# A change to a kernel

A Trainium2 kernel in raw Bass. Each change is traced through the code before it is run; then its result is given, and at the end why.

## The inputs

From the reference program:

~~~python
D_MODEL = 1024
BATCH = 1
SEQ = 512
DEPTH = 1
CTX_LEN = 256
GRID_W = 64
NORM_EPS = 1e-6
A_GROUPS = 8
A_WIDTH = 1024
A_GW = A_WIDTH // A_GROUPS
A_CHUNK = 128
B_HEADS = 8
B_HEAD_DIM = 128
B_WIDTH = B_HEADS * B_HEAD_DIM
B_CHUNK = 64
SHORT_CONV = 3
D_FF = 2816
FFN_CONV = 3
OFF_K = 0
OFF_V = OFF_K + B_WIDTH
OFF_BA = OFF_V + B_WIDTH
OFF_Q = OFF_BA + 4 * B_HEADS
OFF_Z = OFF_Q + B_WIDTH
OFF_U = OFF_Z + B_WIDTH
OFF_AV = OFF_U + A_WIDTH
OFF_GA = OFF_AV + A_WIDTH
OFF_GB = OFF_GA + D_MODEL
IN_COLS = OFF_GB + D_MODEL
STATE_COLS = OFF_Q
_first_inputs = first_inputs
_narrow_inputs = first_inputs
DEPTH_2 = 2
HEAD_DIM = 64
NA_HEADS = 8
NA_WIDTH = NA_HEADS * HEAD_DIM
WIN_R = 8
WIN_C = 16
GQA_Q_HEADS = 8
GQA_KV_HEADS = 2
GQA_GROUP = GQA_Q_HEADS // GQA_KV_HEADS
GQA_WIDTH = GQA_Q_HEADS * HEAD_DIM
GQA_KV_WIDTH = GQA_KV_HEADS * HEAD_DIM
Q_BLOCK = 128
ROPE_THETA = 10000.0
ROT_AXIS = HEAD_DIM // 2
EPS = 1e-6
KV_COLS = 2 * NA_WIDTH + 2 * GQA_KV_WIDTH
def setup_inputs(seed=0):
    out = dict(first_inputs(seed))
    for name, value in second_inputs(seed + 1).items():
        if name != "x":
            out[name + "_2"] = value
    return out
def setup_inputs(seed=0):
    import zlib
    import numpy as np
    out = dict(_drawn_inputs(seed))
    spreads = {}
    factors = {'ctx_2': 8.0,
     'b_ada_2': 8.0,
     'norm_g_2': 8.0,
     'q_norm_a_2': 8.0,
     'k_norm_a_2': 8.0,
     'q_norm_b_2': 8.0,
     'k_norm_b_2': 8.0,
     'rpb_2': 8.0}
    for name, (base, spread) in spreads.items():
        noise = np.random.default_rng([zlib.crc32(name.encode()), seed]).standard_normal(out[name].shape)
        drawn = base * np.exp(spread * noise) if base else spread * noise
        out[name] = jnp.asarray(drawn.astype(out[name].dtype))
    for name, factor in factors.items():
        out[name] = (out[name] * factor).astype(out[name].dtype)
    return out
~~~

## The kernel

This version passes the check below. Parts that the changes do not touch are left out, as marked.

~~~python
from contextlib import ExitStack
import concourse.bass as bass
import numpy as np
from concourse import mybir
F32 = mybir.dt.float32
ACT = mybir.ActivationFunctionType
ALU = mybir.AluOpType
AX_X = mybir.AxisListType.X
P = 128
D = 1024
KT = D // P
SEQ, CTX = 512, 256
# ... lines 13 to 15 left out
HEADS = 8
# ... lines 17 to 33 left out
FREE = 1
# ... lines 35 to 43 left out
T_VA = T_HEAD + 4 * HEADS
T_U = T_VA + 8
T_MERGE = T_U + 8
T_OUT = T_MERGE + 32
T_UP = T_OUT + 8
T_DOWN = T_UP + 2 * FT
T_B2 = T_DOWN + 24
L_VA, L_QK, L_BQK, L_VB, L_Z, L_MERGE, L_OUT, L_ALL = 0, 4, 12, 17, 18, 26, 50, 58
# ... lines 52 to 58 stand in the diff
N_Z, N_MERGE, N_OUT2, N_LAYER = 0, 4, 20, 29
QK_PAIRS, QK_FIRST = (6, 4), (0, 4)
def pair_at(l, stage):
    return N_MIX + N_UP + N_DOWN + N_LAYER * l + QK_PAIRS[l] + stage
def qk_at(l, p):
    return pair_at(l, p - QK_PAIRS[l])
def down_at(p, c):
    return N_MIX + N_UP + 3 * p + c
MOD_RING = 4
# ... lines 68 to 88 left out
def build(nc, a_stream, a_vecs, a_ident, a_con1, a_con2, a_x, a_ctx, a_ctx2, a_wba, a_lnrows, a_ws, a_bs, a_bias,
          a_mods, a_conds, a_out):
    ctx = ExitStack()
    with ctx:
        arena = ctx.enter_context(nc.sbuf_tensor("arena", [P, 53000], F32))
        psum = ctx.enter_context(nc.psum_tensor("psum", [P, 8, 512], F32))
        gc_rows = nc.dram_tensor("gc_rows", (2 * HEADS, TOK), F32).ap()
        sems = {}
        def s(name):
            if name not in sems:
                sems[name] = ctx.enter_context(nc.semaphore(name))
            return sems[name]
# ... lines 101 to 120 left out
        ones = keep.take(P)
        ring = keep.take(RING, SLOT)
        X = keep.take(KT, TOK)
        H = keep.take(KT, TOK)
# ... lines 125 to 134 left out
        OB = b1.take(HEADS, SEQ)
        U = b1.take(8, SEQ)
# ... lines 137 to 164 left out
        S = hp.take(2, 6, P)
# ... lines 166 to 171 left out
        first_sq = arena[:, S_AT:S_AT + 2 * TOK].rearrange("p (a b) -> p a b", a=2)
        pre_rows = flat2(ktok)[:, 0:SEQ]
        ba_rows = flat2(vtok)
# ... lines 175 to 180 stand in the diff
        vst = mp.take(5, XC)
        vsq = mp.take(D)
# ... lines 183 to 188 stand in the diff
        xp = Region(xp_at, 53000)
        mring = xp.take(MOD_RING, D)
# ... lines 191 to 197 left out
        HT = fp.take(4, 4, HALF)
        WS = fp.take(4, 4 * P)
# ... lines 200 to 208 left out
        OBm = [v.rearrange("p (k c) -> p k c", k=4)
               for v in (*(joins[:, D * n:D * n + D] for n in range(3)), lnrows[:, 0, :])]
        plain_sum = xp.take(SEQ)
        thirds = [*(arena[:, cf_at + n * 3 * HALF:cf_at + (n + 1) * 3 * HALF] for n in range(2)),
                  joins[:, 8 * HALF:11 * HALF], rest]
        GT = [[HT[:, n] for n in range(4)],
              [H[:, 4 * j:4 * j + 4, HALF * c:HALF * c + HALF] for j in range(2) for c in range(2)],
              [thirds[n].rearrange("p (k c) -> p k c", k=3) for n in (0, 1, 2, 3)]]
        plain_root = sqb[:, 0, 0:SEQ]
# ... lines 218 to 236 left out
        WS2 = late.take(4, 4 * P)
# ... lines 238 to 241 left out
        MG2 = arena[:, MG2_AT:MG2_AT + KT * TOK].rearrange("p (a b) -> p a b", a=KT)
# ... lines 243 to 311 left out
        def down_rows(c):
            return G[:, 8 * c:8 * c + 2 * DOWN_K[c]]
        def sums_of(v, kt, w):
            return [v[:, n * kt * w:(n + 1) * kt * w].rearrange("p (k c) -> p k c", k=kt) for n in range(4)]
        def quarters(v, kt, w):
            return [[v[:, kt * j:kt * j + kt, w * c:w * c + w] for c in range(2)] for j in range(2)]
# ... lines 318 to 330 left out
        def weights(pe, t, i=None, per=0):
            if i is None:
                pe.wait_ge(s(f"ring{t % RING}"), 16 * (t // RING + 1))
            else:
                pe.wait_ge(s(f"ring{t % RING}"), 16 * (t // RING + 1) + (16 * per // RING) * i)
            return ring[:, t % RING, :]
        @block.tensor
        def _(pe):
            def mm(out, lhsT, rhs, start=True, stop=True):
                return pe.matmul(out, lhsT, rhs, start=start, stop=stop, skip_group_check=True)
            def product(t, rhs, bank, ctx_bank=None, i=None, per=0, kt=KT, k0=0, first=True, last=True,
                        ready=None):
                w = weights(pe, t, i, per)
                for k in range(kt):
                    if ready is not None:
                        pe.wait_ge(s(ready[0]), ready[1] + k + 1)
                    wk = w[:, k * P:(k + 1) * P]
                    m = mm(psum[:, bank, 0:SEQ], wk, rhs[:, k0 + k, 0:SEQ], first and k == 0, last and k == kt - 1)
                    if ctx_bank is not None:
                        m = mm(psum[:, ctx_bank, 0:CTX], wk, rhs[:, k0 + k, SEQ:TOK], k == 0, k == kt - 1)
                m.then_inc(s("used"), 1)
# ... lines 352 to 378 left out
            def seven_products(n, banks, w1, w2, sums, kt, b, bt, input_sums, before=None, ready=None, second=None):
                x, y, z = banks
                a11, a12 = w1[:, 0:kt * P], w1[:, kt * P:2 * kt * P]
                part(x, a11, b[0][0], kt, True, False, ready).then_inc(s("seven"), 1)
                if before is not None:
                    before()
                    pe.wait_ge(s("join"), 3 * n - 1)
                pe.wait_ge(s(input_sums[0]), input_sums[1])
                pe.wait_ge(s("wsum"), 4 * n + 1)
                part(z, sums[:, 0], bt[0], kt, True, False).then_inc(s("seven"), 1)
                part(y, a12, b[1][0], kt, True, True, None if ready is None else (ready[0], ready[1] + kt))\
                    .then_inc(s("seven"), 1)
                if second is not None:
                    second()
                pe.wait_ge(s("wsum"), 4 * n + 2)
                pe.wait_ge(s("snap"), 3 * n + 1)
                if len(input_sums) == 3:
                    pe.wait_ge(s(input_sums[0]), input_sums[2])
                part(x, sums[:, 1], bt[1], kt, False, False).then_inc(s("seven"), 1)
                pe.wait_ge(s("wsum"), 4 * n + 3)
                pe.wait_ge(s("snap"), 3 * n + 2)
                part(z, sums[:, 3], b[1][1], kt, False, True).then_inc(s("seven"), 1)
                pe.wait_ge(s("wsum"), 4 * n + 4)
                pe.wait_ge(s("snap"), 3 * n + 3)
                part(x, sums[:, 2], bt[2], kt, False, False).then_inc(s("seven"), 1)
# ... lines 404 to 611 left out
            for hf in range(2):
                if hf:
                    pe.wait_ge(s("ob"), HEADS + FREE)
# ... lines 615 to 622 left out
            def latent_gate(g):
                pe.wait_ge(s("mixload"), 16 * 5)
                pe.wait_ge(s("vn"), XC)
                pe.wait_ge(s("va"), 8)
                if g >= 4:
                    pe.wait_ge(s("us"), 2 * (g - 4) + 1)
                for c in range(XC):
# ... lines 630 to 646 stand in the diff
                if 2 <= n < 6:
                    pe.wait_ge(s("u"), 2 * (n - 2) + 2 + 4)
                elif 6 <= n < 10:
# ... lines 650 to 680 stand in the diff
                    for b in range(2):
                        wk = weights(pe, T_UP + b)[:, k * P:(k + 1) * P]
                        m = mm(psum[:, b, halves[h]], wk, H[:, k, halves[h]], k == 0, k == KT - 1)
# ... lines 684 to 687 left out
            def up_pair(n, x, t, i=None, before=True):
                def ended():
# ... lines 690 to 696 stand in the diff
                for j in range(2):
                    up_pair(2 * i + 1 + j, 1 - j, T_UP + 4 + 2 * j, i)
            last_product(N_MIX + N_UP - 1, 4, weights(pe, T_UP + 2 * FT - 1), 4, HTq, 2)
            for p in range(4):
# ... lines 701 to 709 left out
                for c, kt in enumerate(DOWN_K):
# ... lines 711 to 713 left out
                    def add_part(to, w, moving):
                        for k in range(kt):
                            m = mm(at[to], w[:, k * P:(k + 1) * P], moving[:, k, :], to in (1, 3, 6, 7) and not c and not k,
# ... lines 717 to 719 left out
                        pe.wait_ge(s("G"), FT + 2)
                    add_part(1, w1[:, 0:kt * P], Gq[0][0]).then_inc(s("seven"), 1)
# ... lines 722 to 730 stand in the diff
                    add_part(6, WS[:, 1], GT[c][1]).then_inc(s("seven"), 1)
                    add_part(7, WS[:, 2], GT[c][2]).then_inc(s("seven"), 1)
                    if c < 2 or p == 3:
                        if c == 2:
                            pe.wait_ge(s("join"), 3 * down_at(p, 0) + 2)
                        add_part(4, w2[:, kt * P:2 * kt * P], GT[c][3]).then_inc(s("used"), 2)
# ... lines 737 to 831 left out
            for l in range(2):
# ... lines 833 to 844 left out
                for k in range(KT):
                    m = near_values(k, range(XC, CH), NORMED["4c" if l else "2c"])
                    if k == 2:
                        pe.wait_ge(s("sqsum"), SUMS[4] + 1 if l else SUMS[2])
                        mm(psum[:, 0, :], ones, sqb[:, 1, 0:SEQ]).then_inc(s("nsum"), 1)
                m.then_inc(s("out_part"), 1)
# ... lines 851 to 853 left out
                def rotate(r):
                    pe.wait_ge(s("b2_qk"), 13 * l + 8 + r + 1 + FREE)
# ... lines 856 to 859 left out
                def head_sum(n):
                    pe.wait_ge(s("b2_hsq"), 13 * l + n + 1)
                    pe.wait_ge(s("b2_hrn"), 13 * l + n + FREE)
# ... lines 863 to 867 left out
                Hq, HTl = quarters(H, 4, w), sums_of(HT2, 4, w)
                banks = (0, 2, 3), (1, 2, 3)
                pe.wait_ge(s("b2_va"), CH * l + CC)
                if l == 0:
                    pe.wait_ge(s("sq"), PRODUCTS[2] + 2 * KT)
                    mm(psum[:, 0, :], ones, plain_sum).then_inc(s("nsum"), 1)
                for n in range(QK_FIRST[l]):
                    if n == 1:
                        pe.wait_ge(s("b2_va"), CH * l + CH)
                    pe.wait_ge(s("b2_raw"), 13 * l + max(n - 1, 0) + FREE)
                    product(T0 + L_QK + n, H, 2 * (n % 2), 2 * (n % 2) + 1)
                    if n:
                        head_sum(n - 1)
                if l:
                    pe.wait_ge(s("b2_raw"), 13 * l + 4 + FREE)
                def ended(p):
                    t = T0 + L_QK + QK_FIRST[l] + 2 * p + 1
                    last_product(qk_at(l, p), banks[qk_at(l, p) % 2][0], weights(pe, t), 4, HTl, 2)
                for p in range(QK_PAIRS[l]):
                    n, a = qk_at(l, p), QK_FIRST[l] + 2 * p
                    def before():
                        head_sum(a - 2)
                        ended(p - 1)
                    if p >= 2:
                        pe.wait_ge(s("b2_raw"), 13 * l + a - 2 + FREE)
# ... lines 893 to 896 left out
                pe.wait_ge(s("b2_raw"), 13 * l + 10 + FREE)
                pe.wait_ge(s("join"), 3 * n + 2)
# ... lines 899 to 924 left out
                pe.wait_ge(s("b2_raw"), 13 * l + 13 + FREE)
                pe.wait_ge(s("b2_vb"), l + 1)
                pe.wait_ge(s("b2_hrn"), 13 * l + 13 + FREE)
# ... lines 928 to 930 left out
                banks = (0, 2, 3), (1, 2, 3)
                ended = None
                def ends(n, w2, kt, bt, slots, input_sums=None):
                    return lambda: last_product(n, banks[n % 2][0], w2, kt, bt, slots, input_sums)
                for j in range(4):
# ... lines 936 to 938 left out
                    wa, wb = weights(pe, t), weights(pe, t + 1)
                    seven_products(n, banks[n % 2], wa, wb, WS2, 4, Hq, HTl, ("xsum", 4 * l + 4), ended)
                    ended = ends(n, wb, 4, HTl, 2)
                for m in range(4):
                    n, t = pair_at(l, N_MERGE) + 4 * m, T0 + L_MERGE + 6 * m
                    for q in range(2):
                        if m:
                            pe.wait_ge(s("b2_mm"), 20 * l + 5 * (m - 1) + 3 * q + 2 + FREE)
                        else:
                            pe.wait_ge(s("b2_z"), 8 * l + 6 + 2 * q + 4)
                        wa, wb = weights(pe, t + 2 * q), weights(pe, t + 2 * q + 1)
                        seven_products(n + q, banks[(n + q) % 2], wa, wb, WS2, 4, Hq, HTl, ("xsum", 4 * l + 4), ended)
                        ended = ends(n + q, wb, 4, HTl, 2)
                    for g in range(2):
                        pe.wait_ge(s("b2_tg"), 16 * l + 4 * m + 2 * g + 2 + FREE)
                        wo = weights(pe, t + 4 + g)
# ... lines 955 to 961 stand in the diff
                    n, t = pair_at(l, N_OUT2) + j, T0 + L_OUT + 2 * j
                    if j < 2:
                        pe.wait_ge(s("b2_mm"), 20 * l + 15 + 3 * j + 2 + FREE)
# ... lines 965 to 973 stand in the diff
                        if k == 2:
                            ended()
                        wk = w[:, k * P:(k + 1) * P]
                        mm(psum[:, slot2(2)[0], 0:SEQ], wk, MG2[:, k, 0:SEQ], k == 0, k == KT - 1)
                        m = mm(psum[:, slot2(2)[1], 0:CTX], wk, MG2[:, k, SEQ:TOK], k == 0, k == KT - 1)
                    m.then_inc(s("used"), 1)
                    w = weights(pe, T0 + L_OUT + 7)
# ... lines 981 to 983 left out
                    m.then_inc(s("out_part"), 1)
# ... lines 985 to 993 left out
        def _(act):
            for name in (
                "u", "b2_hrn", "b2_tg",
            ):
                act.nop().then_inc(s(name), START.get(name, FREE))
            f = act.activation
            def norm_root(n, parts, eps=vec("eps"), to=rnorm):
                act.preload_act_table_set("natural_log_exp_and_others")
                act.wait_ge(s("nsum"), ROOTS[n])
                for a, b, bank in parts:
                    m = f(to[:, a:b], psum[:, bank, 0:b - a], ACT.Ln, bias=eps, scale=1.0 / D)
                m.then_inc(s("nln"), 1)
                act.wait_ge(s("nln"), ROOTS[n])
                a = parts[0][0]
                f(to[:, a:b], to[:, a:b], ACT.Exp, scale=-0.5).then_inc(s("rnorm"), 1)
# ... lines 1009 to 1153 left out
            def snapshots(n, banks, snaps, w, after=True, ended=None, second=None):
                x, _, z = banks
                if after:
                    act.wait_ge(s("join"), 3 * n - 1)
# ... lines 1158 to 1167 left out
            def mix_ended(n):
                act.wait_ge(s("used"), T_U + 2 * n + 2)
                if n < 4:
                    f(U[:, 2 * n + 1, 0:HALF], psum[:, n % 2, 0:HALF], ACT.Gelu_apprx_tanh).then_inc(s("u"), 1)
# ... lines 1172 to 1178 stand in the diff
                          (lambda: mix_ended(n - 1)) if n else (lambda: row_squares(0)),
                          None if n else (lambda: (row_squares(1), row_squares(2))))
                if n == 0:
                    row_squares(3)
                if n < 4 or 8 <= n < 16:
                    if n < 4:
                        a, b, how, scale, done = U[:, 2 * n], U[:, 2 * n + 1], ACT.Gelu_apprx_tanh, 1.0, "u"
# ... lines 1186 to 1189 left out
                    act.wait_ge(s("join"), 3 * n + 2)
                    f(a, a, how, scale=scale).then_inc(s(done), 1)
                    act.wait_ge(s("join"), 3 * n + 3)
# ... lines 1193 to 1205 left out
            def up_tile(n, x, after=True):
                snapshots(N_MIX + n, (4 + x, 6, 7), snaps1, HALF, after)
                act.wait_ge(s("join"), 3 * (N_MIX + n) + 2)
# ... lines 1209 to 1290 left out
            for l in range(2):
# ... lines 1292 to 1295 left out
                if l:
                    norm_root("4c", ((SEQ, TOK, 1),))
                    norm_shift(NORMED["4c"], ((SEQ, TOK, 1),), adaT[:, 24:32, :])
                    norm_root(4, ((0, SEQ, 0),))
                norm_shift(NORMED[4 if l else 2], ((0, SEQ, 0),), adaT[:, 24 * l:24 * l + 8, :])
                act.preload_act_table_set("natural_log_exp_and_others")
                act.wait_ge(s("out_part"), 2 * l + 2)
                for c in range(XC, CH):
                    f(VAt[:, c, :], psum[:, value_bank(c), :], ACT.Copy).then_inc(s("b2_va"), 1)
                act.wait_ge(s("used"), T0 + L_VA + 4)
                for c in range(XC):
                    f(VAt[:, c, :], psum[:, value_bank(c), :], ACT.Copy).then_inc(s("b2_va"), 1)
                if l == 0:
                    norm_root(3, ((0, SEQ, 0),), to=plain_root)
                def square(j):
                    head_square(l, j, KQ[:, j:j + 1, :] if j < 12 else KB[:, None, :])
                for n in range(QK_FIRST[l]):
                    square(n)
                    if n < QK_FIRST[l] - 1:
                        head_root(l, n)
                banks = (0, 2, 3), (1, 2, 3)
                for p in range(QK_PAIRS[l]):
                    n, a = qk_at(l, p), QK_FIRST[l] + 2 * p
# ... lines 1319 to 1336 left out
                banks = (0, 2, 3), (1, 2, 3)
                ended = None
                for j in range(4):
# ... lines 1340 to 1347 left out
                    def ended(x=banks[n % 2][0], used=T0 + L_Z + 2 * j + 2):
                        act.wait_ge(s("used"), used)
                        f(KA[:, 3, 0:w], psum[:, x, 0:w], ACT.Tanh, scale=0.5).then_inc(s("zt"), 1)
                for m in range(4):
                    n = pair_at(l, N_MERGE) + 4 * m
                    for q in range(2):
# ... lines 1354 to 1358 left out
                        def ended(q=q, x=banks[(n + q) % 2][0], used=T0 + L_MERGE + 6 * m + 2 * q + 2):
                            act.wait_ge(s("used"), used)
                            f(KA[:, 2 * q + 1, 0:w], psum[:, x, 0:w], ACT.Tanh, scale=0.5).then_inc(s("b2_tg"), 1)
                    for g in range(2):
                        snapshots(n + 2 + g, banks[(n + g) % 2], snaps2, w, True, ended)
                        ended = None
# ... lines 1365 to 1368 left out
        def _(dve):
# ... lines 1370 to 1374 left out
            tt, ts, stt = dve.tensor_tensor, dve.tensor_scalar, dve.scalar_tensor_tensor
# ... lines 1376 to 1602 left out
                                dve.tensor_copy(S[:, d, 1, :], psum[:, 2 + 2 * d, P:2 * P]).then_inc(s("S"), 1)
# ... lines 1604 to 1608 left out
            def mod_block(b, dst, conds, i=None, per=0):
                ready = 16 * (b // MOD_RING + 1)
# ... lines 1611 to 1623 left out
            def first_input_sum(v, kt, w, to):
                q = quarters(v, kt, w)
                tt(to[0], q[0][1], q[0][0], ALU.subtract).then_inc(s("hsum"), 1)
            def other_input_sums(v, kt, w, to, done):
                q = quarters(v, kt, w)
                tt(to[2], q[1][1], q[0][1], ALU.subtract).then_inc(s("hsum"), 1)
                dve.wait_ge(s("hsum"), done + 2)
                tt(to[1], to[2], q[0][0], ALU.add).then_inc(s("hsum"), 1)
                dve.wait_ge(s("hsum"), done + 3)
                tt(to[3], q[1][0], to[1], ALU.subtract).then_inc(s("hsum"), 1)
# ... lines 1634 to 1650 left out
            OB4, U4 = quarters(OB, 4, HALF), quarters(U, 4, HALF)
# ... lines 1652 to 1669 left out
            def latent_gate(g):
                gated = (mA, mB)[g % 2]
                dve.wait_ge(s("sp"), g + 1)
                if g >= 2:
                    dve.wait_ge(s("us"), 2 * (g - 2) + 2)
                stt(gated, psum[:, 4 + g % 4, :], 1.0, bsr[:, g, None, :].to_broadcast([P, XC, P]), ALU.mult, ALU.add)\
                    .then_inc(s("us"), 1)
                dve.wait_ge(s("us"), 2 * g + 1)
                dve.wait_ge(s("u"), g + 1 + 4)
                tt(U[:, g, :], U[:, g, :], gated, ALU.mult).then_inc(s("us"), 1)
            def mix_joins(n, a, b, mid=None):
                x = n % 2
                join_first(n, 2, snapsM, a[:, 0:HALF], HALF)
                if mid is not None:
                    mid()
                join_second(n, 3, snapsM, a[:, HALF:SEQ], HALF)
                join_fourth(n, x, snapsM, b[:, HALF:SEQ], HALF)
            def mods(m):
                for b in range(2 * m, 2 * m + 2):
                    mod_block(B_GATE1 + b, lambda x: modf[:, 32 + 2 * b + x:33 + 2 * b + x], ((0, 0),))
            def gate_value(j):
                n = 8 + j
                for h, (t, at) in enumerate(((turn_a, 0), (turn_b, 1))):
                    dve.wait_ge(s("gate_tanh"), 2 * j + h + 1)
                    dve.wait_ge(s("mb"), j + 1 + FREE)
                    v = MG[:, 2 * j + at, :]
                    stt(v, t[n % 2], 1.0, v, ALU.add, ALU.mult).then_inc(s("mb"), 1)
            def values_ended(n):
                dve.wait_ge(s("used"), T_U + 2 * n + 2)
                dve.tensor_copy(MG[:, 2 * (n - 4) + 1, 0:HALF], psum[:, n % 2, 0:HALF]).then_inc(s("mb"), 1)
            def add_mix(n, at, tile, v, lo, hi, value=None):
                g = OB[:, tile, lo:hi]
# ... lines 1702 to 1709 stand in the diff
            dve.wait_ge(s("mixload"), 16 * 5)
            for n in range(4):
                if n == 1:
                    row_norm(0)
                mix_joins(n, U[:, 2 * n], U[:, 2 * n + 1], (lambda: row_norm(1)) if n == 1 else None)
# ... lines 1715 to 1718 left out
            dve.wait_ge(s("hsum"), 4 + 3)
            tt(OBm[3], OB4[1][0], OBm[1], ALU.subtract).then_inc(s("hsum"), 1)
# ... lines 1721 to 1727 left out
            for j in range(4):
# ... lines 1729 to 1731 left out
                elif j >= 2:
                    gate_value(j - 2)
                    dve.wait_ge(s("mb"), 4 + 2 * (j - 1) + FREE)
# ... lines 1735 to 1744 left out
            for j in range(4):
# ... lines 1746 to 1748 left out
                if j >= 2:
                    dve.wait_ge(s("mg"), 2 * (j - 1) + FREE)
                else:
                    dve.wait_ge(s("mb"), 4 + 8 + FREE)
                mix_joins(n, a, b)
                dve.wait_ge(s("gate_tanh"), 8 + 2 * j + 2)
                dve.wait_ge(s("join"), 3 * n + 3)
# ... lines 1756 to 1763 stand in the diff
            ts(gate, modT[:, 16:24, :], 0.5, None, ALU.mult).then_inc(s("gate"), 1)
            dve.wait_ge(s("gate"), 1)
            dve.wait_ge(s("biased"), 2)
# ... lines 1767 to 1778 stand in the diff
                    ALU.mult, ALU.add).then_inc(s("xo"), 1)
                dve.wait_ge(s("xo"), k + 1 + h + 4)
                dve.wait_ge(s("sqsum"), SUMS[1] + h - 1)
                tt(sqb[:, 0, a:b], X[:, k, a:b], X[:, k, a:b], ALU.mult).then_inc(s("sq"), 1)
                dve.wait_ge(s("sq"), KT + h)
                tt(sqb[:, 1, a:b], sqb[:, 1, a:b], sqb[:, 0, a:b], ALU.add).then_inc(s("sqsum"), 1)
            dve.wait_ge(s("out_part"), 1)
            last_half(0)
            norm_scale("1a", ((0, CTX, 0),), range(3))
            dve.wait_ge(s("used"), T_OUT + KT)
# ... lines 1789 to 1791 left out
            def outer_up(n, x, a):
# ... lines 1793 to 1796 left out
                stt(c[:, :, 1:GRID_W], a[:, :, 0:GRID_W - 1], w0, c[:, :, 1:GRID_W], ALU.mult, ALU.add)\
                    .then_inc(s("ft"), 1)
                dve.wait_ge(s("ft"), 2 * n + 1)
                stt(c[:, :, 0:GRID_W - 1], a[:, :, 1:GRID_W], w2, c[:, :, 0:GRID_W - 1], ALU.mult, ALU.add)\
                    .then_inc(s("ft"), 1)
            HTq = [HT[:, n] for n in range(4)]
# ... lines 1803 to 1809 stand in the diff
            tt(G[:, 0, :], gl[:, 0, :], psum[:, 1, :], ALU.mult).then_inc(s("G"), 1)
            for b in range(2):
                mod_block(B_ADA + b, lambda x: adaf[:, 2 * b + x:2 * b + x + 1], ((0, 1), (1, 2)))
            def up_tile(n, x, m, i=None, last=False):
                dve.wait_ge(s("ft"), 2 * n + 2)
                join_first(N_MIX + n, 6, snaps1, up_a[:, 0:HALF], HALF)
                join_second(N_MIX + n, 7, snaps1, up_a[:, HALF:SEQ], HALF)
                dve.wait_ge(s("G"), n + 3)
                join_fourth(N_MIX + n, 4 + x, snaps1, up_b, HALF)
# ... lines 1819 to 1825 stand in the diff
                dve.wait_ge(s("used"), T_UP + 2 * n + 4)
                tt(G[:, bass.ds(n + 1, 1), 0:HALF], gl[:, x:x + 1, 0:HALF], psum[:, 4 + x:5 + x, 0:HALF], ALU.mult)\
# ... lines 1828 to 1839 left out
            def late_mod(b):
# ... lines 1841 to 1847 stand in the diff
            dve.wait_ge(s("G"), FT + 2)
# ... lines 1849 to 1859 left out
            for p in range(4):
# ... lines 1861 to 1865 left out
                tt(down_a[:, 0:HALF], psum[:, d, HALF:SEQ], snap_d, ALU.add).then_inc(s("join"), 1)
                dve.wait_ge(s("seven"), 6 * n + 5)
                tt(u2, psum[:, d + 2, 0:HALF], snap_d, ALU.add).then_inc(s("join"), 1)
                dve.wait_ge(s("join"), done + 2)
                tt(u4, psum[:, d + 1, HALF:SEQ], u2, ALU.add).then_inc(s("join"), 1)
                dve.wait_ge(s("join"), done + 3)
                tt(down_a[:, HALF:SEQ], psum[:, d + 1, 0:HALF], u4, ALU.add).then_inc(s("join"), 1)
                dve.wait_ge(s("seven"), 6 * n + 6)
                tt(u3, psum[:, d + 3, 0:HALF], u2, ALU.add).then_inc(s("join"), 1)
                dve.wait_ge(s("join"), done + 5)
                tt(down_b[:, HALF:SEQ], psum[:, d + 1, HALF:SEQ], u3, ALU.add).then_inc(s("join"), 1)
# ... lines 1877 to 1967 left out
            for l in range(2):
# ... lines 1969 to 1979 left out
                banks = (0, 2, 3), (1, 2, 3)
# ... lines 1981 to 1992 left out
                def ended(p):
# ... lines 1994 to 2026 left out
                banks = (0, 2, 3), (1, 2, 3)
                ended = None
# ... lines 2029 to 2031 left out
                for j in range(4):
# ... lines 2033 to 2045 left out
                    def ended(j=j, x=x):
                        dve.wait_ge(s("zt"), 8 * l + 2 * j + 2)
                        stt(KA[:, 3, w:2 * w], KA[:, 3, w:2 * w], 1.0, KA[:, 1, w:2 * w], ALU.add, ALU.mult)
                        stt(KA[:, 3, 0:w], KA[:, 3, 0:w], 1.0, psum[:, x, 0:w], ALU.add, ALU.mult).then_inc(s("zs"), 1)
                        dve.wait_ge(s("zs"), 8 * l + 2 * j + 2)
                        tt(ATT[:, 2 * j + 1, 0:2 * w], ATT[:, 2 * j + 1, 0:2 * w], KA[:, 3, 0:2 * w], ALU.mult)\
                            .then_inc(s("b2_z"), 1)
                def att_sums(g):
# ... lines 2054 to 2060 stand in the diff
                    done = 20 * l + 5 * m + FREE
                    for q in range(2):
                        x, y, z = banks[(n + q) % 2]
                        run(ended)
                        ended = None
# ... lines 2066 to 2068 left out
                        else:
                            dve.wait_ge(s("b2_mg"), 8 * l + 2 * (m - 1) + q + 1 + FREE)
# ... lines 2071 to 2079 left out
                    dve.wait_ge(s("b2_tg"), 16 * l + 4 * m + 4 + FREE)
                    dve.wait_ge(s("join"), 3 * (n + 2) + 2)
                    stt(m0[:, 0:2 * w], a0[:, 0:2 * w], 1.0, m0[:, 0:2 * w], ALU.add, ALU.mult).then_inc(s("b2_mm"), 1)
                    dve.wait_ge(s("join"), 3 * (n + 2) + 3)
                    stt(m1[:, w:2 * w], a1[:, w:2 * w], 1.0, m1[:, w:2 * w], ALU.add, ALU.mult)
                    dve.wait_ge(s("used"), T0 + L_MERGE + 6 * m + 5)
                    stt(m1[:, 0:w], a1[:, 0:w], 1.0, psum[:, x, 0:w], ALU.add, ALU.mult).then_inc(s("b2_mm"), 1)
# ... lines 2087 to 2095 left out
                    dve.wait_ge(s("join"), 3 * (n + 3) + 2)
                    stt(b0[:, 0:2 * w], b0[:, 0:2 * w], 1.0, t0[:, 0:2 * w], ALU.add, ALU.mult).then_inc(s("b2_mm"), 1)
                    dve.wait_ge(s("b2_mm"), done + 3)
                    tt(m0[:, 0:2 * w], m0[:, 0:2 * w], b0[:, 0:2 * w], ALU.add).then_inc(s("b2_mg"), 1)
                    dve.wait_ge(s("join"), 3 * (n + 3) + 3)
                    stt(b1[:, w:2 * w], b1[:, w:2 * w], 1.0, t1[:, w:2 * w], ALU.add, ALU.mult).then_inc(s("b2_mm"), 1)
                    dve.wait_ge(s("b2_mm"), done + 4)
                    tt(m1[:, w:2 * w], m1[:, w:2 * w], b1[:, w:2 * w], ALU.add).then_inc(s("merged"), 1)
                    def ended(m=m, x=x, done=done, m1=m1, b1=b1):
                        dve.wait_ge(s("used"), T0 + L_MERGE + 6 * m + 6)
# ... lines 2106 to 2112 stand in the diff
                run(ended)
                dve.wait_ge(s("hsum"), sums + 2)
                tt(Mt[1], Mt[2], Mq[0][0], ALU.add).then_inc(s("hsum"), 1)
                dve.wait_ge(s("hsum"), sums + 3)
                dve.wait_ge(s("b2_mg"), 8 * l + 8 + FREE)
                tt(Mt[3], Mq[1][0], Mt[1], ALU.subtract).then_inc(s("hsum"), 1)
# ... lines 2119 to 2129 left out
                def last_squares(n, a, b):
                    dve.wait_ge(s("b2_xo"), 2 * (KT - 1) + n + 8)
                    dve.wait_ge(s("sqsum"), SUMS[4] + n - 2)
                    tt(sqb[:, 0, a:b], X[:, KT - 1, a:b], X[:, KT - 1, a:b], ALU.mult).then_inc(s("sq"), 1)
# ... lines 2134 to 2178 left out
        def _(pool):
# ... lines 2180 to 2222 left out
            pool.wait_ge(s("ob"), HEADS + FREE)
# ... lines 2224 to 2229 left out
            def weight_sums(n, w1, w2, kt, to, after=True):
                a11, a12, a21, a22 = (w[:, kt * P * c:kt * P * c + kt * P] for w in (w1, w2) for c in range(2))
                sums = [to[:, v, 0:kt * P] for v in range(4)]
                if after:
                    pool.wait_ge(s("seven"), 6 * n - 4)
                add(sums[0], a21, a22, ALU.add).then_inc(s("wsum"), 1)
                pool.wait_ge(s("wsum"), 4 * n + 1)
                if after:
                    pool.wait_ge(s("seven"), 6 * n - 2)
                add(sums[1], sums[0], a11, ALU.subtract).then_inc(s("wsum"), 1)
                pool.wait_ge(s("wsum"), 4 * n + 2)
                if after:
                    pool.wait_ge(s("seven"), 6 * n - 1)
                add(sums[3], a12, sums[1], ALU.subtract).then_inc(s("wsum"), 1)
                if after:
                    pool.wait_ge(s("seven"), 6 * n)
# ... lines 2246 to 2252 stand in the diff
            def down_sums(n, w1, w2, kt):
                a11, a12, a21, a22 = (w[:, kt * P * c:kt * P * c + kt * P] for w in (w1, w2) for c in range(2))
                sums = [WS[:, v, 0:kt * P] for v in range(4)]
                pool.wait_ge(s("seven"), 6 * n - 2)
                add(sums[0], a21, a22, ALU.add).then_inc(s("wsum"), 1)
                pool.wait_ge(s("wsum"), 4 * n + 1)
                pool.wait_ge(s("seven"), 6 * n - 1)
                add(sums[1], sums[0], a11, ALU.subtract).then_inc(s("wsum"), 1)
                pool.wait_ge(s("wsum"), 4 * n + 2)
                add(sums[3], a12, sums[1], ALU.subtract).then_inc(s("wsum"), 1)
                pool.wait_ge(s("seven"), 6 * n)
                add(sums[2], a11, a21, ALU.subtract).then_inc(s("wsum"), 1)
# ... lines 2265 to 2284 left out
            for l in range(2):
                us, g = units(l), unit_base(l)
                w, T0 = half_of(l), T_B2 + L_ALL * l
                hq, to = quarters(H, 4, w), sums_of(HT2, 4, w)
# ... lines 2289 to 2475 left out
~~~

## The check

Each version is built for the chip and then run in the instruction-level simulator with its race detector on. The run must end, and the outputs must be finite and agree with the reference within bounds. A version can fail by a data race, a semaphore race, a deadlock, NaN or inf, wrong values, a read of memory that it has not written, or a refusal by the build. The simulator fills memory that was never written with NaN and refuses most reads of bytes that still belong to an earlier tile.

## Change 1, to the kernel above

~~~diff
--- before.py
+++ after.py
@@ -52,7 +52,7 @@
 T_ALL = T_B2 + 2 * L_ALL
 HALF = SEQ // 2
 WIDE = TOK // 2
-N_MIX = 20
+N_MIX, N_OUT1 = 23, 20
 N_UP = FT - 1
 N_DOWN = 12
 DOWN_K = 4, 4, 3
@@ -175,6 +175,7 @@
         gt = arena[:, M_at:M_at + 12 * CH * 16].rearrange("p (a c n) -> p a c n", a=12, c=CH)
         mp = Region(HERE + (HEADS + 16) * SEQ, 53000)
         lnrows = mp.take(2, D)
+        ws_at = mp.at
         wsT = mp.take(8, P)
         bsr = mp.take(8, P)
         vsum = mp.take(8)
@@ -183,6 +184,7 @@
         mA, mB, tA, tB = mp.take(SEQ), mp.take(SEQ), mp.take(SEQ), mp.take(SEQ)
         MG = VA.rearrange("p a (b c) -> p (a b) c", c=SEQ)
         turn_a, turn_b = (mA, mB), (tA, tB)
+        WSo = arena[:, ws_at:ws_at + 4 * 4 * P].rearrange("p (a b) -> p a b", a=4)
         WSm = arena[:, sqb_at:sqb_at + 4 * 4 * P].rearrange("p (a b) -> p a b", a=4)
         Hm = [v[:, 4 * j:4 * j + 4, SEQ:TOK] for v in (H, X) for j in range(2)]
         xp_at = 39100
@@ -630,17 +632,12 @@
                     m = mm(psum[:, 4 + g % 4, c * P:(c + 1) * P], VA[:, c, g * P:(g + 1) * P], wsT[:, g, :])
                 m.then_inc(s("sp"), 1)
             pe.wait_ge(s("va"), 4)
-            H4, OB4, U4 = (quarters(v, 4, HALF) for v in (H, OB, U))
-            mix = [(H4, Hm, 4)] * 4 + [(OB4, OBm, 8)] * 4 + [(H4, Hm, 4)] * 8 + [(U4, OBm, 12)] * 4
+            H4, OB4, U4, MG4 = (quarters(v, 4, HALF) for v in (H, OB, U, MG))
+            mix = [(H4, Hm, 4)] * 4 + [(OB4, OBm, 8)] * 4 + [(H4, Hm, 4)] * 8 + [(U4, OBm, 12)] * 4 + [(MG4, Hm, 16)] * 3
             def mix_ended(n):
                 last_product(n, n % 2, weights(pe, T_U + 2 * n + 1), 4, mix[n][1], 2)
             for n in range(N_MIX):
                 b, bt, sums = mix[n]
-                def before():
-                    mix_ended(n - 1)
-                    if n == 4:
-                        for g in range(4, 8):
-                            latent_gate(g)
                 def second():
                     for g in range(4):
                         latent_gate(g)
@@ -650,31 +647,43 @@
                     pe.wait_ge(s("mb"), n - 6 + 1 + FREE)
                 elif 10 <= n < 18:
                     pe.wait_ge(s("gate_tanh"), 2 * (n - 10) + 2)
-                elif n >= 18:
+                elif 18 <= n < 22:
                     pe.wait_ge(s("mg"), 2 * (n - 18) + 2 + FREE)
+                elif n == 22:
+                    pe.wait_ge(s("xo"), 2 + 4)
                 if n == 16:
                     pe.wait_ge(s("us"), 2 * 8)
-                seven_products(n, (n % 2, 2, 3), weights(pe, T_U + 2 * n), weights(pe, T_U + 2 * n + 1), WSm, 4, b, bt,
+                if n == N_OUT1:
+                    pe.wait_ge(s("mg"), 4 + FREE)
+                def before():
+                    mix_ended(n - 1)
+                    if n == 4:
+                        for g in range(4, 8):
+                            latent_gate(g)
+                    if n == N_OUT1:
+                        pe.wait_ge(s("mg"), 8 + FREE)
+                seven_products(n, (n % 2, 2, 3), weights(pe, T_U + 2 * n), weights(pe, T_U + 2 * n + 1),
+                               WSm if n < N_OUT1 else WSo, 4, b, bt,
                                ("hsum", sums - 3, sums), before if n else None, None, second if n == 3 else None)
-            mix_ended(N_MIX - 1)
             halves = slice(0, CTX), slice(CTX, SEQ)
             def half_sum(h):
                 pe.wait_ge(s("sqsum"), SUMS[1] + h)
                 mm(psum[:, 4 + h, 0:CTX], ones, sqb[:, 1, halves[h]]).then_inc(s("nsum"), 1)
-            for j in range(KT):
-                pe.wait_ge(s("xo"), j - 3 + 4)
-                if j < KT - 1:
-                    product(T_OUT + j, MG, 4 + j % 4, None, ready=None if j else ("mg", FREE))
-                    continue
-                w = weights(pe, T_OUT + j)
+            def half_out(bank, h):
+                w = weights(pe, T_OUT + KT - 1)
                 for k in range(KT):
-                    m = mm(psum[:, 7, halves[0]], w[:, k * P:(k + 1) * P], MG[:, k, halves[0]], k == 0, k == KT - 1)
-                m.then_inc(s("out_part"), 1)
-                for k in range(KT):
-                    m = mm(psum[:, 2, halves[1]], w[:, k * P:(k + 1) * P], MG[:, k, halves[1]], k == 0, k == KT - 1)
-                    if k == 4:
+                    m = mm(psum[:, bank, halves[h]], w[:, k * P:(k + 1) * P], MG[:, k, halves[h]], k == 0, k == KT - 1)
+                    if h and k == 4:
                         half_sum(0)
-                m.then_inc(s("used"), 1)
+                return m
+            w = weights(pe, T_OUT + KT - 2)
+            for k in range(KT):
+                m = mm(psum[:, 6, :], w[:, k * P:(k + 1) * P], MG[:, k, :], k == 0, k == KT - 1)
+                if k == 1:
+                    mix_ended(N_MIX - 1)
+            m.then_inc(s("used"), 1)
+            half_out(7, 0).then_inc(s("out_part"), 1)
+            half_out(2, 1).then_inc(s("used"), 1)
             for h in range(2):
                 for k in range(KT):
                     pe.wait_ge(s("H"), NORMED[("1a", "1b")[h]] + k + 1)
@@ -690,7 +699,7 @@
                     last_product(N_MIX + n - 1, 5 - x, weights(pe, t - 1, i, 4), 4, HTq, 2)
                 pe.wait_ge(s("G"), n + 2)
                 seven_products(N_MIX + n, (4 + x, 6, 7), weights(pe, t, i, 4), weights(pe, t + 1, i, 4), WS, 4, H4, HTq,
-                               ("hsum", 13, 16), ended if before else None)
+                               ("hsum", 17, 20), ended if before else None)
             HTq = [HT[:, n] for n in range(4)]
             up_pair(0, 0, T_UP + 2, before=False)
             with pe.Fori(0, (N_UP - 1) // 2) as i:
@@ -722,9 +731,9 @@
                     add_part(2, w1[:, kt * P:2 * kt * P], Gq[1][0]).then_inc(s("seven"), 1)
                     pe.wait_ge(s("wsum"), 4 * n + 3)
                     add_part(3, WS[:, 3], Gq[1][1]).then_inc(s("seven"), 1)
-                    pe.wait_ge(s("hsum"), 16 + 4 * c + 1)
+                    pe.wait_ge(s("hsum"), 20 + 4 * c + 1)
                     add_part(5, WS[:, 0], GT[c][0]).then_inc(s("seven"), 1)
-                    pe.wait_ge(s("hsum"), 16 + 4 * c + 4)
+                    pe.wait_ge(s("hsum"), 20 + 4 * c + 4)
                     pe.wait_ge(s("wsum"), 4 * n + 4)
                     if c == 2 and p < 3:
                         add_part(4, w2[:, kt * P:2 * kt * P], GT[c][3]).then_inc(s("used"), 2)
@@ -955,7 +964,7 @@
                         Ag = quarters(ATT[:, PAIRS * g:PAIRS * g + PAIRS], 2, w)
                         At = sums_of(ATT_T[:, g], 2, w)
                         seven_products(n + 2 + g, banks[(n + g) % 2], wo[:, 0:SEQ], wo[:, SEQ:2 * SEQ], WS2, 2, Ag, At,
-                                       ("hsum", 28 + 12 * l + 4 * g + 4), ended)
+                                       ("hsum", 32 + 12 * l + 4 * g + 4), ended)
                         ended = ends(n + 2 + g, wo[:, SEQ:2 * SEQ], 2, At, 1)
                 Mq, Mt = quarters(MG2, 4, w), sums_of(HT2, 4, w)
                 for j in range(4 - (l == 0)):
@@ -965,9 +974,9 @@
                     else:
                         pe.wait_ge(s("b2_xo"), 16 * l + (2 - l) * 2 * (j - 1) + 8)
                     wa, wb = weights(pe, t), weights(pe, t + 1)
-                    seven_products(n, banks[n % 2], wa, wb, WS2, 4, Mq, Mt, ("hsum", 28 + 12 * l + 9, 28 + 12 * l + 11),
+                    seven_products(n, banks[n % 2], wa, wb, WS2, 4, Mq, Mt, ("hsum", 32 + 12 * l + 9, 32 + 12 * l + 11),
                                    ended, None if j else ("b2_mg", 8 * l + FREE))
-                    ended = ends(n, wb, 4, Mt, 2, 28 + 12 * l + 12)
+                    ended = ends(n, wb, 4, Mt, 2, 32 + 12 * l + 12)
                 if l == 0:
                     w = weights(pe, T0 + L_OUT + 6)
                     for k in range(KT):
@@ -1172,7 +1181,7 @@
                 elif 8 <= n < 16:
                     to = turn_b[n % 2] if n < 12 else OB[:, 2 * (n - 12) + 1]
                     f(to[:, 0:HALF], psum[:, n % 2, 0:HALF], ACT.Tanh, scale=0.5).then_inc(s("gate_tanh"), 1)
-                if n == 15:
+                if n == N_MIX - 1:
                     act.dma_start(X[:, :, SEQ:TOK], a_ctx2).then_inc(s("b2load"), 16)
             for n in range(N_MIX):
                 snapshots(n, (n % 2, 2, 3), snapsM, HALF, n > 0,
@@ -1702,8 +1711,7 @@
                 stt(v[:, lo:hi], g, 1.0, v[:, lo:hi] if value is None else value, ALU.add, ALU.mult).then_inc(s("ma"), 1)
                 dve.wait_ge(s("ma"), 3 * (n - 16) + at + FREE)
                 m = tt(MG[:, tile, lo:hi], MG[:, tile, lo:hi], v[:, lo:hi], ALU.add)
-                if at != 2:
-                    m.then_inc(s("mg"), 1)
+                m.then_inc(s("mb" if at == 2 else "mg"), 1)
             def mix_last(n):
                 dve.wait_ge(s("used"), T_U + 2 * n + 2)
                 add_mix(n, 3, 2 * (n - 16) + 1, turn_b[n % 2], 0, HALF, psum[:, n % 2, 0:HALF])
@@ -1756,8 +1764,20 @@
                 dve.wait_ge(s("mb"), 4 + 2 * (j + 1) + FREE)
                 add_mix(n, 1, 2 * j, a, 0, SEQ)
                 add_mix(n, 2, 2 * j + 1, b, HALF, SEQ)
-                mods(12 + j)
-            mix_last(N_MIX - 1)
+                if j < 3:
+                    mods(12 + j)
+            MG4 = quarters(MG, 4, HALF)
+            dve.wait_ge(s("mg"), 7 + FREE)
+            dve.wait_ge(s("mb"), 12 + 4 + FREE)
+            first_input_sum(MG, 4, HALF, Hm)
+            tt(Hm[2], MG4[1][1], MG4[0][1], ALU.subtract).then_inc(s("hsum"), 1)
+            mix_last(N_OUT1 - 1)
+            dve.wait_ge(s("hsum"), 12 + 2)
+            tt(Hm[1], Hm[2], MG4[0][0], ALU.add).then_inc(s("hsum"), 1)
+            dve.wait_ge(s("hsum"), 12 + 3)
+            dve.wait_ge(s("mg"), 8 + FREE)
+            tt(Hm[3], MG4[1][0], Hm[1], ALU.subtract).then_inc(s("hsum"), 1)
+            mods(15)
             add_bias(B_NORM2, modT, "b_mod", 16, 8, 1)
             add_bias(B_ADA, modT, "b_mod", 24, 24, 1)
             dve.wait_ge(s("biased"), 1)
@@ -1767,12 +1787,28 @@
             gatef = gate.rearrange("p k c -> p (k c)")
             squares_begin(1)
             gain_times_scale(1, vec("norm2", 0, 8), modT[:, 32:40, :])
-            for k in range(KT - 1):
-                dve.wait_ge(s("used"), T_OUT + k + 1)
-                stt(X[:, k, 0:SEQ], psum[:, 4 + k % 4, :], gatef[:, 2 * k:2 * k + 1], X[:, k, 0:SEQ],
-                    ALU.mult, ALU.add).then_inc(s("xo"), 1)
+            def add_out(k, v, a, b):
+                return stt(X[:, k, a:b], v, gatef[:, 2 * k:2 * k + 1], X[:, k, a:b], ALU.mult, ALU.add)
+            def out_squares(k):
                 dve.wait_ge(s("xo"), k + 1 + 4)
                 squares_add(1, k, SEQ)
+            for j in range(3):
+                n, k = N_OUT1 + j, 2 * j
+                a, b = turn_a[j % 2], turn_b[j % 2]
+                if j == 2:
+                    dve.wait_ge(s("xo"), 2 + 4)
+                mix_joins(n, a, b)
+                dve.wait_ge(s("join"), 3 * n + 2)
+                add_out(k, a, 0, SEQ).then_inc(s("xo"), 1)
+                dve.wait_ge(s("join"), 3 * n + 3)
+                add_out(k + 1, b[:, HALF:SEQ], HALF, SEQ)
+                out_squares(k)
+                dve.wait_ge(s("used"), T_OUT + k + 2)
+                add_out(k + 1, psum[:, n % 2, 0:HALF], 0, HALF).then_inc(s("xo"), 1)
+                out_squares(k + 1)
+            dve.wait_ge(s("used"), T_OUT + KT - 1)
+            add_out(KT - 2, psum[:, 6, :], 0, SEQ).then_inc(s("xo"), 1)
+            out_squares(KT - 2)
             def last_half(h):
                 k, a, b = KT - 1, CTX * h, CTX * h + CTX
                 stt(X[:, k, a:b], psum[:, 2 if h else 7, a:b], gatef[:, 2 * k:2 * k + 1], X[:, k, a:b],
@@ -1803,7 +1839,7 @@
             dve.wait_ge(s("H"), NORMED["1b"] + 4)
             first_input_sum(H, 4, HALF, HTq)
             dve.wait_ge(s("H"), NORMED["1b"] + KT)
-            other_input_sums(H, 4, HALF, HTq, 12)
+            other_input_sums(H, 4, HALF, HTq, 16)
             outer_up(0, 0, psum[:, 0, :])
             dve.wait_ge(s("fg"), 1)
             dve.wait_ge(s("used"), T_UP + 2)
@@ -1819,7 +1855,7 @@
                 if last:
                     first_input_sum(down_rows(0), 4, HALF, GT[0])
                     dve.wait_ge(s("used"), T_UP + 2 * n + 4)
-                    other_input_sums(down_rows(0), 4, HALF, GT[0], 16)
+                    other_input_sums(down_rows(0), 4, HALF, GT[0], 20)
                 outer_up(n + 1, x, up_a)
                 dve.wait_ge(s("fg"), n + 2)
                 tt(G[:, bass.ds(n + 1, 1), HALF:SEQ], gl[:, x:x + 1, HALF:SEQ], up_b[:, None, :], ALU.mult)
@@ -1841,7 +1877,7 @@
                 mod_block(B_ADA + b, lambda x: adaf[:, 2 * b + x:2 * b + x + 1], ((0, 1), (1, 2)))
             def part_sums(c):
                 first_input_sum(down_rows(c), DOWN_K[c], HALF, GT[c])
-                other_input_sums(down_rows(c), DOWN_K[c], HALF, GT[c], 16 + 4 * c)
+                other_input_sums(down_rows(c), DOWN_K[c], HALF, GT[c], 20 + 4 * c)
             part_sums(1)
             late_mod(42)
             late_mod(43)
@@ -2054,7 +2090,7 @@
                     a, to = ATT[:, PAIRS * g:PAIRS * g + PAIRS], sums_of(ATT_T[:, g], 2, w)
                     dve.wait_ge(s("b2_z"), 8 * l + 4 * g + 4 + 4)
                     first_input_sum(a, 2, w, to)
-                    other_input_sums(a, 2, w, to, 28 + 12 * l + 4 * g)
+                    other_input_sums(a, 2, w, to, 32 + 12 * l + 4 * g)
                 Mt = sums_of(HT2, 4, w)
                 for m in range(4):
                     n = pair_at(l, N_MERGE) + 4 * m
@@ -2106,7 +2142,7 @@
                         stt(b1[:, 0:w], b1[:, 0:w], 1.0, psum[:, x, 0:w], ALU.add, ALU.mult).then_inc(s("b2_mm"), 1)
                         dve.wait_ge(s("b2_mm"), done + 5)
                         tt(m1[:, 0:w], m1[:, 0:w], b1[:, 0:w], ALU.add).then_inc(s("b2_mg"), 1)
-                Mq, sums = quarters(MG2, 4, w), 28 + 12 * l + 8
+                Mq, sums = quarters(MG2, 4, w), 32 + 12 * l + 8
                 first_input_sum(MG2, 4, w, Mt)
                 dve.wait_ge(s("merged"), 4 * l + 4)
                 tt(Mt[2], Mq[1][1], Mq[0][1], ALU.subtract).then_inc(s("hsum"), 1)
@@ -2246,7 +2282,7 @@
                 add(sums[2], a11, a21, ALU.subtract).then_inc(s("wsum"), 1)
             for n in range(N_MIX):
                 t = T_U + 2 * n
-                weight_sums(n, weights(pool, t), weights(pool, t + 1), 4, WSm, n > 0)
+                weight_sums(n, weights(pool, t), weights(pool, t + 1), 4, WSm if n < N_OUT1 else WSo, n > 0)
                 if 5 <= n < 19:
                     for b in range(2 * n - 6, 2 * n - 4):
                         load_mod(b, b % MOD_RING)
~~~

### Trace

1. Hunks in order.
- `N_MIX` becomes 23, with `N_OUT1 = 20`.
- `ws_at` and `WSo` overlay 2048 columns from `wsT`.
- PE: three products over `MG`/`Hm`; tile 6 in bank 6; tile 7 in banks 7 and 2.
- `hsum` constants rise by 4.
- ACT moves the `a_ctx2` load from n=15 to n=22.
- DVE: the at=2 increment goes to `mb`, `MG` input sums are added, and the residual is added from joins.
- Pool: `WSo` from n=20.

2. Tile numbers. `T_OUT = T_MERGE + 32 = T_U + 40`. At n=20 the tiles are T_OUT and T_OUT+1; at n=22 they are T_OUT+4 and T_OUT+5. Tile T_OUT+j was read as eight K blocks for output tile j. `seven_products` takes `w1[:, 0:kt*P]` and `w1[:, kt*P:2*kt*P]`, K blocks 0-3 and 4-7 of one output tile, so the same packing serves. T_OUT+6 and T_OUT+7 stay plain.

3. `used`. The wait after pair n is T_U+2n+2, giving T_OUT+2, +4, +6. DVE waits `T_OUT + k + 2` with k=0,2,4, which is the same. Bank 6 then gives T_OUT+7, met by `T_OUT + KT - 1`; `half_out(2, 1)` gives T_OUT+8, the kept wait. The half in bank 7 increments `out_part`.

4. `hsum`. Twelve increments precede. The new ones are 13 (Hm[0]), 14 (Hm[2]), 15 (Hm[1]) and 16 (Hm[3]). The waits 14 and 15 protect the two dependent reads. PE gets `sums - 3 = 13` and 16. The H sums become 17..20 and the down sums 21..32, matching every printed base 16, 20 and 32.

5. Are the `MG` sums taken from finished tiles? at=1 and at=3 increment `mg`, two per pair. Before `mix_last(19)` there are 4+3 = 7, as in `7 + FREE`. The right half of tile 7 comes from at=2 of n=19, now `mb`: 12 earlier plus 4, as in `12 + 4 + FREE`. Hm[3] reads the left half of tile 7 after `8 + FREE`. The signs match `other_input_sums`. Earlier `mb` waits reach at most 4+8+FREE, already met before the new increments begin.

6. Is `Hm` free? Its last earlier PE readers are n=12..15. DVE has passed `mix_last(18)`, which waits on `used` T_U+38, after those reads. The ctx2 DMA overwrites the X context columns, Hm[2] and Hm[3]. It now sits at n=22 behind `used` T_OUT+6, after the last product read Hm[3].

7. Is the DMA at n=22 ever issued? The loop's `ended` is `mix_ended(n - 1)`, reaching only 21. n=22 needs a call after the loop, in the left-out ACT lines. Formerly such a call for 19 would only have been a wait, so its presence cannot be inferred firmly. The point stays unresolved and counts as a risk of a hang on the `b2load` consumer.

8. PE at n=20. It waits `mg` 2*2+2+FREE = 6+FREE, freeing bank 0 of n=18. Tiles 0..3 left are complete at 4. `before()` runs `mix_ended(19)` first, letting DVE's `mix_last(19)` bring `mg` to 8+FREE; only then comes that wait. No cycle forms. a12 reads tiles 4..7 left, complete. The right halves are covered by `hsum` 16, whose producer followed both the `mb` and `mg` waits.

9. Banks 0 and 1. n=21 waits 6+2+FREE = 8+FREE, after `mix_last(19)` read bank 1. n=22 waits `xo` 2+4, which the bank 0 read for k=1 raises. That DVE operation needs `used` T_OUT+2, produced in `before` of n=21. This closes without a cycle.

10. Turn buffers. j=0 writes mA/tA and j=1 writes mB/tB. The tB read of `mix_last(19)` was waited by `mg` 8+FREE. j=2 reuses mA/tA after `xo` 6, whose increment follows both residual reads of j=0. The reads of `a` and `b` wait joins 3n+2 and 3n+3.

11. `WSo`. `wsT` is 8*128 and `bsr` 8*128, together 2048, exactly 4*4*128. The last `wsT` reads are PE's own gates. The last `bsr` read precedes `us` 16, which PE waits at n=16; Pool writes sums for n=20 only after `seven` 116. It is therefore ordered. Moving off `WSm` is what lets `squares_begin(1)` use `sqb`: n=19 finished reading `WSm` before `mix_last(19)`.

12. Could Pool's first up-projection `WS` write hit `WSo` or the turn buffers? Its base and pool waits are left out, so no fault can be shown.

13. Bank 2 in `half_out(2, 1)` formerly sat behind `xo` waits. Now joins of n=22 read bank 2 shortly before. `mix_ended(22)` runs at k=1 of tile 6. `join_fourth(n, x, ...)` is passed bank x, which the last product then accumulates into, so that product has to follow join 3n+3, later than both reads of banks 2 and 3. PE keeps issue order afterwards; the Trainium skill's TensorE page says matmuls start and complete in program order. The deciding wait inside `last_product` is left out, yet its need is visible.

14. Banks 6 and 7 were last read by the latent gates, covered by `us` 16. Tile 6's `MG` reads follow `mg` and `hsum`. `half_sum(0)` needs `last_half(0)`, which needs `out_part` and T_OUT+7, both issued before it.

15. `xo`: 4 at start, six from pairs, one for tile 6 gives 11; `last_half(0)` makes 12 = 7+1+0+4. `mods(15)` needs blocks 30 and 31, loaded by Pool at n=18, so it cannot stall.

16. Weighing: every printed count agrees. The riskiest new access is the bank 2 write after the joins of n=22, closed by the last product following `join_fourth`. The remaining doubt is the ACT call for n=22. The forecast is a pass.

Verdict before the run: it passes the check (chance of passing: 75 in 100).

### Result

The version failed with a data race.

~~~text
PsumBankConflict: PSUM bank conflict (core 0): Activation READ(psum) and the earlier PE WRITE(psum) both use PSUM bank 0, partitions 0-31, and nothing orders them: the earlier instruction is PE instruction #6122 and engine Activation is only synchronized with PE instructions through #6118.
Prior Instruction I-7562 :  PE Matmult out=[dt.float32@psum_set:[[4096, 128], [1, 384]]] in=[dt.float32@arena_set+13175:[[53000, 128], [1, 384]], dt.float32@arena_set+1015:[[53000, 128], [1, 128]]] start_tensor_calc=False stop_tensor_calc=False tile_size=(128, 128) tile_position=(0, 0)  update:S[seven]++1
Current Instruction I-14069 : ACT Activation wait:S[nsum]>=6 out=[dt.float32@arena_set+17247:[[53000, 128], [1, 512]]] in=[dt.float32@psum_set:[[4096, 128], [1, 512]], dt.float32@arena_set+369:[[53000, 128], [1, 1]], 0.0009765625, 0] func=ActivationFunctionType.Ln  update:S[nln]++1
~~~

## Trying a fix

The PE write is the first 384-column product of a second-block pair, in bank 0. The Activation read is the `Ln` of `norm_root(3, ((0, SEQ, 0),), to=plain_root)`, waiting `nsum` 6. `qk_at(0, 0)` is `N_MIX + N_UP + N_DOWN`: formerly 20 + 21 + 12 = 53, so `banks[1]`, bank 1; `N_MIX` 23 makes it 56, bank 0. PE writes `plain_sum` there, then overwrites it unordered. The repair must hold that pair until `Ln` has read; `nln` at `ROOTS[3]` says so. Moving the sum would change both engines; renumbering would break the `seven` and `join` counts. `N_LAYER` is 29, so each layer takes the parity the other had, which their shared code already served. Layer 1 waits `b2_raw` for its four plain tiles before its pairs.

~~~diff
--- before.py
+++ after.py
@@ -881,4 +881,5 @@
                     pe.wait_ge(s("sq"), PRODUCTS[2] + 2 * KT)
                     mm(psum[:, 0, :], ones, plain_sum).then_inc(s("nsum"), 1)
+                    pe.wait_ge(s("nln"), ROOTS[3])
                 for n in range(QK_FIRST[l]):
                     if n == 1:
~~~

The `nln` increment rides on the `Ln` that reads bank 0, so the first pair can write only afterwards. ACT needs the value products and `nsum` 6, likely all issued by PE before the new wait, so no cycle should form. No count or space changes. The remaining risk is a left-out fixed bank beside a parity bank, above all the last output tiles of layer 0, whose third pair now ends in bank 0. Chance of passing: 77 in 100.

The patched version passed the check.

The pass confirms that holding PE until the `Ln` has read bank 0 removes the reported race and that the wait closes no cycle; the patched version was not run on a chip. This cures the fault. It gives up the overlap of that `Ln` with PE's first pair. Putting the sum and its read in bank 1 would likely keep it, although the value banks are left out. That the shared code serves both parities was a guess at left-out lines.

## Why change 1 failed

The rule is that a PSUM bank which one engine still reads may be written by another only behind a wait that covers the read. The Trainium skill's PSUM page gives it per bank and quadrant. Before the change, parity kept the first pair off the sum's bank. The next pair, which did use that bank, came after PE's `snap` wait inside the first pair, whose increment stands behind the `Ln` in ACT's order.

On a chip. A chip could be harmed too if the two overlap (not run). The Trainium skill's PSUM page says a TensorE write against a ScalarE read of one bank and quadrant raises `PSUM_COLLISION` with mostly wrong data. The write could also replace the sum before Ln reads it.

The trace in hindsight. Step 1 noted only "`N_MIX` becomes 23", and no later step followed that name into the second block. The steps after it recounted tiles and semaphores and checked buffers and banks around the edited region, and step 16 took "every printed count agrees" as enough. That assumed that beyond the edited region a pair index matters only through its counts, though there too it picks the bank by parity.

Step 16 named the bank 2 write after the joins of n=22 as the riskiest access, while the clash lay in lines that the diff leaves alone. The printed `pair_at`, `qk_at`, `QK_FIRST`, both `banks` lines on PE, and the fixed bank 0 in the `plain_sum` matmul and in `norm_root(3, ...)` were enough to raise the question. Whether the pair waited for the `Ln` could not be settled from them alone, since lines 893 to 896 of the pair's code are left out.

Step 7's doubt about the ACT call for n=22 is no fault: the patched version leaves those lines unchanged and its run ends. Steps 9 and 14 hold, but they cover only banks of the region that the diff edits.

To carry over. When a change alters a base from which pair numbers are counted, recompute each number's parity wherever it selects a PSUM bank, including code the diff leaves alone, and compare it with neighbouring accesses to the bank it now names, fixed ones included. Where two engines now share a bank, find the wait that orders them.
